# A change to a kernel

A Trainium2 kernel in Tile. Each change is traced through the code before it is run; then its result is given, and at the end why.

## The inputs

From the reference program:

~~~python
D_MODEL = 1024
BATCH = 1
SEQ = 128
DEPTH = 1
DEC_BATCH = 1
DEC_SEQ = 512
PAST_LEN = 128
GRID_W = 64
POS_BASE = 10000.0
N_DIR = 2
N_HEADS = 4
HEAD_DK = D_MODEL // (2 * N_HEADS)
HEAD_DV = D_MODEL // N_HEADS
DK = N_HEADS * HEAD_DK
DV = N_HEADS * HEAD_DV
GATE_RANK = 16
GATE_TAU = 16.0
CHUNK = 64
S5_WIDTH = D_MODEL // 2
S5_GROUP = 16
S5_GROUPS = S5_WIDTH // S5_GROUP
S5_STATE = 64
D_FF = 4 * D_MODEL
N_MOD = 6
EPS = 1e-6
SPLITS = (DK, DK, DV, DV, N_DIR * GATE_RANK, S5_WIDTH, D_MODEL, D_MODEL)
SPLIT_IDX = tuple(int(i) for i in np.cumsum(SPLITS)[:-1])
D_IN = int(sum(SPLITS))
kernel_name = "hybrid_gla_s5_diffusion_step"
_first_inputs = setup_inputs
_narrow_inputs = setup_inputs
~~~

The reference program's inputs, by name, type and shape:

~~~text
x_prompt: float32 [1, 128, 1024]
x_sample: float32 [1, 512, 1024]
c: float32 [1, 1024]
cache_gla_state: float32 [1, 1, 2, 4, 128, 256]
state_s5_re: float32 [1, 1, 2, 32, 64]
state_s5_im: float32 [1, 1, 2, 32, 64]
c_ctx: float32 [1024]
w_mod: float32 [1, 1024, 6144]
b_mod: float32 [1, 6144]
norm1_g: float32 [1, 1024]
w_in: float32 [1, 1024, 5664]
w_gate_up: float32 [1, 2, 16, 512]
b_gate: float32 [1, 2, 512]
gla_norm_g: float32 [1, 256]
w_proj_gla: float32 [1, 1024, 1024]
s5_lam_re: float32 [1, 2, 32, 64]
s5_lam_im: float32 [1, 2, 32, 64]
s5_log_step: float32 [1, 2, 32]
s5_b_re: float32 [1, 2, 32, 64, 16]
s5_b_im: float32 [1, 2, 32, 64, 16]
s5_c_re: float32 [1, 2, 32, 16, 64]
s5_c_im: float32 [1, 2, 32, 16, 64]
s5_d: float32 [1, 512]
w_glu: float32 [1, 512, 512]
b_glu: float32 [1, 512]
w_proj_s5: float32 [1, 512, 1024]
w_out: float32 [1, 1024, 1024]
norm2_g: float32 [1, 1024]
w_ff1: float32 [1, 1024, 4096]
w_ff2: float32 [1, 4096, 1024]
final_g: float32 [1024]
~~~

## The kernel

This version passes the check below. Parts that the changes do not touch are left out, as marked.

~~~python
import numpy as np
import concourse.bass as bass
import concourse.tile as tile
from concourse import mybir
F32 = mybir.dt.float32
F32R = mybir.dt.float32r
BF16 = mybir.dt.bfloat16
I32 = mybir.dt.int32
U32 = mybir.dt.uint32
AF = mybir.ActivationFunctionType
ALU = mybir.AluOpType
ADD, SUB, MUL, MIN, MAX = ALU.add, ALU.subtract, ALU.mult, ALU.min, ALU.max
PSUM = bass.MemoryType.PSUM
# ... lines 14 to 23 left out
class Sides:
    LEAD, WINDOW = 0.4, 1.5
    def __init__(self):
        self.now = dict(PE=0.0, V=0.0, S=0.0, G=0.0, D=0.0)
        self.end, self.todo = {}, []
        self.held, self.free_at, self.used = set(), [0.0] * 4, []
        self.turn = [0, 1, 2, 3]
        self.lazy = set()
    def add(self, name, steps, after=(), banks=0, at=0.0, first=False, lazy=False):
# ... lines 33 to 47 left out
    def pick(self):
        i = min((i for i in self.turn if i not in self.held), key=lambda i: (i in self.used, self.free_at[i]))
        self.turn.remove(i)
        self.turn.append(i)
        self.used.append(i)
        return i
    def run(self, task):
        name, eng, us, fn, after, banks, at = task
# ... lines 56 to 58 left out
        self.used = []
        fn()
        for i in self.used:
            self.free_at[i] = t
        self.used = []
        self.end[name] = t + 0.15
    def fits(self, task):
        name, eng, us, fn, after, banks, at = task
# ... lines 67 to 105 left out
        self.raw, self.parts = {}, {}
# ... lines 107 to 115 left out
            t = self.pool.tile([128, 1024], F32, tag="raw", name="raw", bufs=RAW_BUFS)
# ... lines 117 to 144 left out
        hi, lo = (self.pool.tile([128, 1024], F32R, tag=t, name=t, bufs=2) for t in ("whi", "wlo"))
# ... lines 146 to 164 left out
def hybrid(tc, A, O):
# ... lines 166 to 179 left out
    with contextlib.ExitStack() as ctx:
        cp = ctx.enter_context(tc.tile_pool(name="c", bufs=1))
        wp = ctx.enter_context(tc.tile_pool(name="w", bufs=1))
        big = ctx.enter_context(tc.tile_pool(name="big", bufs=1))
        pp = ctx.enter_context(tc.tile_pool(name="ps", bufs=1, space=PSUM))
        dp = ctx.enter_context(tc.tile_pool(name="d", bufs=1, space=DRAM))
        ctx.enter_context(tc.manual_schedule())
        def mm2():
            return pp.tile([128, 2, 512], F32, tag="mm", name="mm", bufs=2)
        sd = Sides()
        def aux(hold=False):
            i = sd.pick()
            if hold:
                sd.held.add(i)
            t = pp.tile([128, 512], F32, tag=f"aux{i}", name=f"aux{i}")
            return (t, i) if hold else t
        def free(i):
            sd.held.discard(i)
            sd.used.append(i)
# ... lines 199 to 245 left out
        xb = big.tile([128, 1920], F32, tag="XB", name="XB")
# ... lines 247 to 409 left out
        def lam_t():
            for half in range(2):
                LAM[half], LAM["i", half] = aux(True)
# ... lines 413 to 475 left out
        st = [mm2()[:, 0, 0:320] for _ in range(2)]
        mb = aux()
# ... lines 478 to 514 left out
        idle = aux()
# ... lines 516 to 543 left out
        tp = aux()
# ... lines 545 to 592 left out
        def tok_banks():
            a, b, (c, i) = mm2(), mm2(), aux(True)
            return [a[:, 0], a[:, 1], b[:, 0], b[:, 1], c], i
        def feat_part(ps, parts, hi, lo, first, n, nk=8, sub=0, lead=None):
# ... lines 597 to 605 left out
        def feat_mm(parts, hi, lo, nk=8, sub=0):
            ps = mm2()
# ... lines 608 to 612 left out
        def evac(o, ps, func=AF.Copy, **kw):
# ... lines 614 to 618 left out
        def mod_next():
# ... lines 620 to 624 left out
            sd.used = []
            if kt == 0:
                mbanks[bi], mbanks["i"] = aux(True)
# ... lines 628 to 693 left out
        def s5_t1(q, d):
            for a in range(2):
                p, S5["Ti", a, d] = aux(True)
# ... lines 697 to 704 left out
        def s5_k1(q):
            kp, S5["k"] = aux(True)
# ... lines 707 to 754 left out
        def s5_ub(q):
            for a in range(2):
                p, S5["Ui", a] = aux(True)
# ... lines 758 to 765 left out
        def s5_v(q, d):
            (pr_, i0), (pi_, i1) = aux(True), aux(True)
# ... lines 768 to 822 left out
        def s5_y1(q, a):
            p, S5["yi", a] = aux(True)
# ... lines 825 to 834 left out
        def s5_o1(q, a):
            p, S5["Oi", a] = aux(True)
# ... lines 837 to 854 left out
        def s5_f2():
            S5["f"], S5["fi"] = aux(True)
# ... lines 857 to 884 left out
        def add_h(name, ks, steps, at):
            g = {}
            def first(i):
                if i == 0:
                    g["b"], g["i"] = aux(True)
# ... lines 890 to 905 left out
        sd.now = dict(PE=20.0, V=22.0, S=22.0, G=26.0, D=20.0)
# ... lines 907 to 948 left out
        sd.free_at[ubi] = sd.spend("S", 1.7, sd.now["PE"])
# ... lines 950 to 993 left out
        sd.used = []
        tail, bki = aux(True)
        for cb in range(2):
            pair = mm2(), mm2()
# ... lines 998 to 1003 left out
            if cb == 0:
                sd.room(1)
                sd.used = []
                tail, bki = aux(True)
# ... lines 1008 to 1018 left out
        xb = big.tile([128, 1920], F32, tag="XB", name="XB")
# ... lines 1020 to 1025 left out
        def logistic(o, ps, copy=None):
# ... lines 1027 to 1040 left out
        def follow(name, steps, after=()):
# ... lines 1042 to 1059 left out
        wglr = mm2()
# ... lines 1061 to 1073 left out
        def gr_1():
            for c in range(2):
                GR[c], GR["i", c] = aux(True)
# ... lines 1077 to 1096 left out
        def gla_z(h, d):
# ... lines 1098 to 1101 left out
            def z0():
                for c in range(2):
                    g[c], g["i", c] = aux(True)
# ... lines 1105 to 1171 left out
        def gla_scores(h):
            g = GL.setdefault("sc", {})
            def s0_():
                for i in range(3):
                    g[i], g["i", i] = aux(True)
# ... lines 1177 to 1199 left out
        def gla_kT(h, d):
            g = GL.setdefault("k", {})
            def k0():
                g[d], g["i", d] = aux(True)
# ... lines 1204 to 1210 left out
        def gla_fin(h):
            g = GL.setdefault("f", {})
            def f0():
                g[0], g["i"] = aux(True)
# ... lines 1215 to 1222 left out
        def gla_state(h, i):
            g = GL.setdefault(("s", i), {})
            def s0_():
                g[0], g["i"] = aux(True)
# ... lines 1227 to 1235 left out
        def gla_o(h, tiles):
            g = GL.setdefault(("o", tiles), {})
            def o0():
                g[0], g["i"] = aux(True)
# ... lines 1240 to 1265 left out
        def gla_og(h):
            srv = lambda: sr[h // 2][:, (2 * h) % 4 * T:((2 * h) % 4 + 2) * T]
            g = GL.setdefault("og", {})
            def g0():
                for i in range(3):
                    g[i], g["i", i] = aux(True)
# ... lines 1272 to 1440 left out
        def n2_t(t, a):
# ... lines 1442 to 1444 left out
            def t0():
                g["p"], g["i"] = aux(True)
# ... lines 1447 to 1456 left out
        for t in range(5):
            sd.used = []
            tbank[t] = aux(True)
# ... lines 1460 to 1481 left out
        pair = [(mm2(), WS.get(f1 + f, 1 - f)) for f in range(2)]
# ... lines 1483 to 1527 left out
            sd.add("S3", sums(3, (qf(0, 0, 0), qf(0, 0, 1), SUB), (s3, qf(1, 0, 0), ADD), (s3, qf(1, 0, 1), SUB)))
            sd.add("S2", sums(2, (qf(0, 1, 1), s3, SUB), (s2, qf(1, 1, 1), ADD)), ["S3"])
            sd.add("S1s", split_steps(1), ["S1"])
            sd.add("S4", sums(4, (qf(0, 1, 0), s2, SUB), (s4, qf(1, 1, 0), ADD)), ["S2"])
            sd.add("S2s", split_steps(2), ["S4"])
            sd.add("S3s", split_steps(3), ["S2"])
        def part_of(n):
            def get(part):
                def at(k):
                    for ks, hi, lo in pieces[n]:
                        if ks.start <= k < ks.stop:
                            return (lo if part else hi)[:, k - ks.start]
                return at
            return get(0), get(1)
        def quad_of(kh, m):
            return (lambda k: quad(0, kh, m)[:, k]), (lambda k: quad(1, kh, m)[:, k])
        OPS = [quad_of(0, 0), part_of(1), part_of(2), quad_of(1, 0), part_of(3), quad_of(0, 1), quad_of(1, 1)]
        NSTD = 6
        for f in range(2, NSTD):
            if f == 2:
                add_sums()
            if f < NSTD - 1:
                ps = feat_unit(f1 + f, H2H, H2L)
                relu2(f, ps)
        pairs = [(f, f + 1) for f in range(NSTD, 32, 2)]
        blocks, ring7 = {}, {}
        T_a, T_b = spare
        def block(g):
            j, i = divmod(g, 7)
            if j >= len(pairs):
                return
            ua, ub = (f1 + f for f in pairs[j])
            if g % 2 == 0:
                ring7[g // 2] = [wp.tile([128, 1024], F32R, tag=t, name=t, bufs=2) for t in ("whi", "wlo")]
            hi, lo = (x[:, g % 2 * 512:g % 2 * 512 + 512] for x in ring7[g // 2])
            if i == 0 or i == 3:
                src = WS.whole(ua)[:, 512 * (i == 3):512 * (i == 3) + 512]
            elif i == 5:
                src = WS.whole(ub)[:, 512:1024]
            elif i == 1:
                tt(T_a, WS.whole(ub)[:, 0:512], WS.whole(ua)[:, 0:512], SUB)
                src = T_a
            elif i == 2:
                tt(T_b, WS.whole(ub)[:, 512:1024], T_a, SUB)
                src = T_b
            elif i == 4:
                src = WS.whole(ub)[:, 0:512]
                tt(src, WS.whole(ub)[:, 512:1024], src, SUB)
            else:
                src = T_a
            if i == 3:
                tt(T_a, src, T_b, SUB)
            S.activation(hi, src, AF.Copy)
            tt(lo, src, f32v(hi), SUB)
            blocks[g] = hi, lo
            if i == 3:
                WS.done(ua)
            elif i == 5:
                WS.done(ub)
        def product(o, g, start, stop):
            (wh, wl), (hi, lo) = blocks.pop(g), OPS[g % 7]
            for k in range(4):
                cols = slice(k * 128, (k + 1) * 128)
                mm(o, wh[:, cols], hi(k), start=start and k == 0, stop=False)
                mm(o, wh[:, cols], lo(k), start=False, stop=False)
                mm(o, wl[:, cols], hi(k), start=False, stop=stop and k == 3)
        owe = []
        def settle(n=None):
            for fn in owe[:n]:
                fn()
            del owe[:n]
        first, second = slice(0, 320), slice(320, T)
        for g in range(2):
            block(g)
        ps = feat_mm(WS.get(f1 + NSTD - 1, 0), H2H, H2L)
        relu2(NSTD - 1, ps)
        WS.cut = f2_
        for n in ("S1", "S3", "S2", "S1s", "S4", "S2s", "S3s"):
            sd.chain(n, False)
        for eng, us, fn in split_steps(4):
# ... lines 1608 to 1615 stand in the diff
            settle(3)
            block(g + 2)
            product(z, g + 1, True, False)
            S.activation(a[:, first], x, AF.Copy)
            block(g + 3)
            settle()
            product(x, g + 2, False, False)
            S.activation(b[:, second], z, AF.Copy)
            block(g + 4)
            product(y, g + 3, True, True)
            S.activation(b[:, first], x, AF.Copy)
            block(g + 5)
            product(x, g + 4, False, False)
            tt(a[:, first], y, a[:, first], ADD)
            block(g + 6)
            if last:
                WS.ahead(f2_)
            product(z, g + 5, False, True)
            tt(b[:, second], x, b[:, second], ADD)
            S.activation(a[:, first], a[:, first], AF.Relu)
            block(g + 7)
            if last:
                cut_act(0)
                sd.finish(f"w{f2_}.0", f"w{f2_}")
            product(x, g + 6, False, True)
            tt(b[:, first], z, b[:, first], ADD)
            block(g + 8)
            if last:
                cut_act(1)
            owe += [lambda x=x, a=a: S.activation(a[:, second], x, AF.Relu), lambda b=b: S.activation(b, b, AF.Relu),
                    lambda b=b: S.activation(b, b, AF.Square), lambda a=a: S.activation(a, a, AF.Square)]
            sd.now["PE"] += 12.35
            for e in "SV":
                sd.now[e] = max(sd.now[e], sd.now["PE"])
        settle()
        gt2 = gate_tile("gate2")
        hr = [H(i, F32R) for i in range(4)]
        fg = spare
        f2 = U_UNITS["ff2"]
        slot = {kp: 16 + j for j, kp in enumerate((0, 1, 2, 3, 4, 12, 5, 6, 13, 7, 8, 14, 9, 10, 15, 11))}
        for j in range(4):
            WS.place[f2 + slot[12 + j]] = lambda j=j: (hr[j][:, 0:1024], hr[j][:, 1024:2048])
        def ahl(n):
            r = ring[n]
            return lambda k: r[:, (k % 2) * T:(k % 2 + 1) * T], lambda k: r[:, (2 + k % 2) * T:(3 + k % 2) * T]
        bk, bki = tok_banks()
        for kp in range(16):
            hi, lo = ahl(kp)
            tok_unit(f2 + kp, hi, lo, (2 * kp, 2 * kp + 1), bk, kp == 0, kp == 15)
            if kp < 15:
                cut_act(kp + 2)
        sd.used = []
        more = [aux(True) for _ in range(3)]
        add_res("rb", bk, gt2, spare, bki)
        sd.finish("rb0.0", "rb1.0")
        cut_act(17)
        c = mm2()
        bk2 = [c[:, 0], more[0][0], more[1][0], more[2][0], c[:, 1]]
        for kp in range(12):
            n = 16 + kp
            hi, lo = ahl(n)
            s = slot[kp]
            nxt = slot[kp + 1] if kp < 11 else slot[15]
            tok_unit(f2 + s, hi, lo, (2 * kp, 2 * kp + 1), bk2, kp == 0, False, ahead=nxt - s, order=(1, 2, 3, 0, 4))
            cut_act(n + 2)
            if kp == 4:
                sd.force("rb4")
                spread(free1k, A["fg"])
            if kp == 8:
                hb = big.tile([128, 5120], F32R, tag="hh", name="hb")
                yo = big.tile([128, 5, 1024], F32, tag="hl", name="yo")
                for t in range(5):
                    tt(yo[:, t, 0:512], x1[0][:, t], fg[0], MUL, G)
            if kp in (8, 9):
                cut_act(n + 6, hb[:, (kp - 8) * 2560:(kp - 7) * 2560])
        part = sc[:, 0, 24:25]
        for t in range(5):
            tl = slice(t * 128, (t + 1) * 128)
            y, r = yo[:, t], rs5[:, t:t + 1]
            steps = ((bk2[t], 0, 512, 512),) if t < 4 else ((bk2[t], 0, 256, 512), (aux(True)[0], 256, 256, 256))
            for c, (bank, c0, n, m) in enumerate(steps):
                for kp in (12, 14, 15, 13):
                    hi, lo = ahl(16 + kp)
                    wh, wl = WS.parts[f2 + slot[kp]]
                    for i in range(2):
                        k, cols, begin = 2 * kp + i, slice(i * 512 + c0, i * 512 + c0 + n), c == 1 and kp == 12 and i == 0
                        mm(bank[:, 0:n], hi(k)[:, tl], wh[:, cols], start=begin, stop=False)
                        mm(bank[:, 0:n], hi(k)[:, tl], wl[:, cols], start=False, stop=False)
                        mm(bank[:, 0:n], lo(k)[:, tl], wh[:, cols], start=False, stop=(k == 27))
                tmp, x = y[:, 512 + c0:512 + c0 + m], x1[1][:, t, c0:c0 + m]
                tt(tmp, bank[:, 0:m], gt2(t, 1)[:, c0:c0 + m], MUL)
                tt(x, x, tmp, ADD)
                first = t == 4 and c == 0
                S.activation(tmp[:, 0:n], x[:, 0:n], AF.Square, accum_out=part if first else st5[:, 1, t:t + 1])
                if first:
                    stt(st5[:, 0, t:t + 1], part, 1.0 / 1024, st5[:, 0, t:t + 1], MUL, ADD)
            res_rstd(t)
            res_newton(t)
            S.activation(y[:, 0:512], y[:, 0:512], AF.Copy, scale=r)
            if t < 4:
                S.activation(y[:, 512:1024], x1[1][:, t], AF.Copy, scale=r)
                tt(y[:, 512:1024], y[:, 512:1024], fg[1], MUL, G)
            else:
                stt(y[:, 512:1024], x1[1][:, t], r, fg[1], MUL, MUL)
            for a in range(2):
                nc.sync.dma_start(O["y"][t][:, a * 512:(a + 1) * 512], y[:, a * 512:(a + 1) * 512])
def layout(inp):
    g = {k: np.asarray(v) for k, v in inp.items()}
    f = np.float32
    x = np.concatenate([g["x_sample"][0], g["x_prompt"][0]], 0)
    out = {}
    out["xT"] = np.ascontiguousarray(x.T.reshape(8, 128, T).transpose(1, 0, 2)).reshape(128, 8 * T)
    out["xt"] = np.ascontiguousarray(x.reshape(5, 128, 2, 512).transpose(2, 1, 0, 3)).reshape(2, 128, 2560)
    def feat(w):
        k, n = w.shape
        return w.reshape(k // 128, 128, n // 128, 128).transpose(2, 1, 0, 3).reshape(n // 128, 128, k)
    def feat2(w):
        k, n = w.shape
# ... lines 1734 to 1831 left out
~~~

## The check

Each version is built for the chip and then run in the instruction-level simulator with its race detector on. The run must end, and the outputs must be finite and agree with the reference within bounds. A version can fail by a data race, a semaphore race, a deadlock, NaN or inf, wrong values, a read of memory that it has not written, or a refusal by the build. The simulator fills memory that was never written with NaN and refuses most reads of bytes that still belong to an earlier tile. Tile gives a tile its slot at its first write; tiles of one tag take their slots in the order in which the code first writes them, while other ready work may be reordered; a deadlock over slots is found when the kernel is built. The race detector takes semaphore waits and drains, with what follows from them, as order. Queue order serves between TensorE's matmuls and transposes, except in the row-tile case below; on another engine it does not order a compute instruction's write after an earlier compute instruction's read, whatever the distance. It also counts as data races, when nothing orders them, two engines on one PSUM bank and 32-partition quadrant, reads included; two matmuls from different row tiles of one tiling mode into one bank and quadrant; and two Pool instructions in which different Q7 cores both read or both write the same 16 partitions, the cores being counted from each operand's start partition. A wait on an engine's compute instruction covers its earlier compute instructions. Most reads of SBUF or PSUM bytes last written under another tensor's name are refused, padding included.

## Change 1, to the kernel above

~~~diff
--- before.py
+++ after.py
@@ -1608,8 +1608,7 @@
             fn()
         for j, (fa, fb) in enumerate(pairs):
             g = 7 * j
-            m, z = mm2(), aux()[:, 0:320]
-            x, y = m[:, 0, 0:320], m[:, 1, 0:320]
+            x, y, z = mm2()[:, 0, 0:320], aux()[:, 0:320], aux()[:, 0:320]
             a, b = ACT_(fa), ACT_(fb)
             last = j == len(pairs) - 1
             product(x, g, True, False)
~~~

### Trace

1. The diff has one hunk, at the top of `for j, (fa, fb) in enumerate(pairs)`. Before, `m` was one mm tile (tag "mm", bufs 2, two banks), with x in half 0, y in half 1, and z in one aux bank. Now x is half 0 of an mm tile, and y and z are two separate `aux()` calls, with y called first. Tags touched are mm and aux0..aux3. Slices stay [128, 320] fp32, and no index of a product changes.

2. Legality and space. Two mm tiles of two banks and four aux tags of one bank make 8 banks, the PSUM total the Trainium skill gives, and no tag is added. 320 fp32 is 1280 bytes, inside a 2 KiB bank. Matmul outputs, ScalarE reads and VectorE reads in PSUM remain legal. Each `tt` with y or z has one PSUM input, the other being a or b. Nothing is refused here.

3. Accumulation flags, taking x, y and z in three different banks. x starts with `product(x, g, True, False)` and continues at g+2, g+4 and g+6. z starts at g+1 and continues at g+5. y is `product(y, g + 3, True, True)`. The Trainium skill's PSUM page says a first matmul clears the written bits of its whole bank; with separate banks no sum is disturbed. This holds only if y and z really are in different banks.

4. Can the two `aux()` calls return one tag? `pick` takes the min over unheld i of `(i in self.used, self.free_at[i])`, in the order of `self.turn`. It appends i to `used` and moves i to the end of `turn`. It does not change `free_at`. So the choice avoids a repeat while an index outside `used` exists; afterwards only `free_at` decides, and `turn` only breaks ties.

5. What empties `used` in the loop? `run` sets it to [] around a task, and some other code outside tasks writes `sd.used = []` before its picks. The loop body has no such line. `block`, `product` and `settle` as printed call no scheduler task; `cut_act` and `sd.finish` come only under `last`. The loop does change `sd.now` and, through its picks, adds to `used`, but it does not change `free_at`. The inside of `WS.whole` and `WS.done` is left out and is not guessed at.

6. Trips by hand. `range(6, 32, 2)` gives 13 pairs. Take `used` empty after the chained tasks and nothing held. Trip 0: y takes A, z takes B. Trip 1: y takes C, z takes D; `used` now holds all four. Trip 2: every key starts with True, so y takes the index with least `free_at`, say A. A goes to the end of `turn`, but its key is still least, so z takes A too. Trips 3 to 12 repeat this. If indices were held or already in `used`, the repeat comes sooner. A tie for the least `free_at` would be the only rescue visible.

7. Are ties likely? `run` writes one t to all indices used in a task, so a task freeing several banks could tie them. The last aux users printed before this loop are the per-tile `n2_t` banks, picked one at a time; their release lines are left out. Distinct times look more likely, but it is not proved.

8. Consequence of one tag for y and z. `tag=f"aux{i}"` in pool `ps` has bufs=1. First writes follow code order: z at `product(z, g + 1, True, False)`, then y at `product(y, g + 3, True, True)`. y's first matmul therefore needs z's tile released. z's last accesses are `product(z, g + 5, False, True)` and `tt(b[:, first], z, b[:, first], ADD)`, both later in the code. The TensorE queue would hold y's product in front of z's second product, so z cannot be released until y has run. That is a cycle over slots, found at the build.

9. Does the earlier form have this? It made one `aux()` per trip; a repeated index from trip 4 on only makes a trip's z follow the previous z, whose last read `tt(b[:, first], z, ...)` stands before the next first write. So the single pick was safe where a pair is not.

10. Remaining places. The delayed `owe` lambdas read x in the next trip, after the next x's first product; mm has two slots, so the old tile stays live. x and y no longer share a tile, and that costs nothing.

11. Weighing. The forecast is a slot deadlock at about the third pair, when y and z get the same single-buffer aux tag. The remaining doubt is the unseen `free_at` values and whether an unseen WS call resets `used`; with different tags the version would pass.

Verdict before the run: it deadlocks (chance of passing: 27 in 100).

### Result

The version deadlocked.

~~~text
DeadlockException: Deadlock detected!
Tile XB_8189 (needed by I-8190, InstDMACopy from kernel.py::1344) is waiting for a slot of tag 'XB' (without tag= or offset=, a tile's tag is its name) of pool 'big' (bufs=1); all of that tag's slots are held by XB_6281.
Tile aux0_6782 (needed by I-6841, InstMatmult from kernel.py::178) is waiting for a slot of tag 'aux0' (without tag= or offset=, a tile's tag is its name) of pool 'ps' (bufs=1); all of that tag's slots are held by aux0_6783.
Tile whi_6871 (needed by I-6873, InstActivation from kernel.py::1580) is waiting for a slot of tag 'whi' (without tag= or offset=, a tile's tag is its name) of pool 'w' (bufs=2); all of that tag's slots are held by whi_6799, whi_6836.
Tile raw_6948 (needed by I-6949, InstDMACopy from kernel.py::119) is waiting for a slot of tag 'raw' (without tag= or offset=, a tile's tag is its name) of pool 'w' (bufs=3); all of that tag's slots are held by raw_6730, raw_6820, raw_6856.
If the tiles on a line above must be live at the same time, raise bufs= for their tag or give some of them another tag.
  line 1824, in kernel: with tile.TileContext(nc) as tc:
~~~

## Trying a fix

Steps 4, 6 and 8 found this fault: y and z share one single-buffer tag. The message's second line shows it: aux0_6782, needed by matmul I-6841, waits for the slot held by aux0_6783, the next tile made. Each pair of picks needs an empty `used`.

~~~diff
--- before.py
+++ after.py
@@ -1609,4 +1609,5 @@
         for j, (fa, fb) in enumerate(pairs):
             g = 7 * j
+            sd.used = []
             x, y, z = mm2()[:, 0, 0:320], aux()[:, 0:320], aux()[:, 0:320]
             a, b = ACT_(fa), ACT_(fb)
~~~

With `used` emptied on every trip, z's pick must avoid y's index while two indices are unheld. The four held picks after the loop suggest that none is held here. Repeats between trips wait only for reads earlier in the code, and no tag or bank is added. The remaining risks are an unseen holder and a different aux pick after the loop; both look small. Chance of passing: 88 in 100.

The patched version passed the check.

The run confirms that emptying `used` before each pair of picks removes the deadlock and leaves no second fault that the check sees; it shows nothing of a chip, where it was not run. The patch cures the fault and keeps the change. The line on aux0_6782 is the message's second Tile line, and its third line in all. "Each pair of picks needs an empty `used`" is too strong: two unheld indices outside it are enough. By the printed code, taking y with `aux(True)` and freeing its index after z's pick would also serve; that was not run.

## Why change 1 failed

The rule that decides the case is in the code: each aux tag has one buffer, so two tiles that must be live together need two tags, and `pick` promises two `aux()` calls without hold different indices only while an unheld one outside `used` is left for the second call. Before the change y lay in half 1 of the mm tile, and the single `aux()` of a trip had no partner to meet.

On a chip. The build stops while the instructions are being ordered, so no program exists and nothing reaches a chip.

The trace in hindsight. Step 4 decided it, by seeing that `pick` leaves `free_at` alone, and step 8 turned the shared tag into a cycle over one slot; both hold. Step 7 calls the `n2_t` banks the last aux users printed before the loop, but `tbank[t] = aux(True)` is printed after them; the forecast did not rest on it.

Step 6 also says that the repeat comes sooner if indices were held or already in `used`. With one such index it does not: in trip 1 y takes the last fresh index, and z takes the one with least `free_at`, which is not y's because fresh indices are taken in order of `free_at`. With two such indices the repeat can come in trip 1.

Step 6 assumed an empty `used`, and steps 5 and 7 left open what `WS.whole` and `WS.done` do and what the `free_at` values are. The failing run settles the outcome: the picks coincided, on aux0. The passing run agrees, since emptying `used` was enough. The message does not give the trip, so "about the third pair" remains unconfirmed.

To carry over. When a change takes two tiles per trip from a picker of single-buffer tags, run the picker by hand until its used set is full and check whether both calls can return one tag. If they can, compare the first write of one tile with the last read of the other.
